# A change to a kernel

A Trainium2 kernel in raw Bass. Each change is traced through the code before it is run; then its result is given, and at the end why.

## The inputs

From the reference program:

~~~python
D_MODEL = 1024
BATCH = 1
SEQ = 128
DEPTH = 1
DEC_BATCH = 1
DEC_SEQ = 512
PAST_LEN = 128
GRID_W = 64
N_HEADS = 8
KV_HEADS = 2
HEAD_DIM = 128
Q_GROUP = N_HEADS // KV_HEADS
ATTN_WIDTH = N_HEADS * HEAD_DIM
KV_WIDTH = KV_HEADS * HEAD_DIM
WINDOW = 128
BLOCK = 128
ROPE_BASE = 10000.0
ROPE_AXIS_FREQS = HEAD_DIM // 4
LRU_WIDTH = 1024
LRU_BLOCKS = 8
LRU_BLOCK_W = LRU_WIDTH // LRU_BLOCKS
LRU_C = 8.0
CONV_W = 4
CONV_PAD_LEFT = 2
PEER_HEADS = 8
N_KEYS = 128
N_EXPERTS = N_KEYS * N_KEYS
PK_DIM = 256
PK_HALF = PK_DIM // 2
PEER_TOPK = 16
PEER_CHUNK = 128
NORM_EPS = 1e-6
NEG_INF = -1e30
IN_COLS = ATTN_WIDTH + 2 * KV_WIDTH + 2 * LRU_WIDTH + 2 * D_MODEL
IN_SPLITS = (ATTN_WIDTH,
             ATTN_WIDTH + KV_WIDTH,
             ATTN_WIDTH + 2 * KV_WIDTH,
             ATTN_WIDTH + 2 * KV_WIDTH + LRU_WIDTH,
             ATTN_WIDTH + 2 * KV_WIDTH + 2 * LRU_WIDTH,
             ATTN_WIDTH + 2 * KV_WIDTH + 2 * LRU_WIDTH + D_MODEL)
~~~

The reference program's inputs, by name, type and shape:

~~~text
x_prompt: float32 [1, 128, 1024]
x_sample: float32 [1, 512, 1024]
c: float32 [1, 1024]
cache_k: float32 [1, 1, 128, 2, 128]
cache_v: float32 [1, 1, 128, 2, 128]
state_h_fwd: float32 [1, 1, 1024]
state_h_bwd: float32 [1, 1, 1024]
c_ctx: float32 [1024]
norm_attn_g: float32 [1, 1024]
norm_ffn_g: float32 [1, 1024]
final_g: float32 [1024]
w_ada: float32 [1, 1024, 6144]
b_ada: float32 [1, 6144]
w_in: float32 [1, 1024, 5632]
attn_sink: float32 [1, 8]
conv_w: float32 [1, 4, 1024]
conv_b: float32 [1, 1024]
lru_w_a: float32 [1, 2, 8, 128, 128]
lru_b_a: float32 [1, 2, 1024]
lru_w_i: float32 [1, 2, 8, 128, 128]
lru_b_i: float32 [1, 2, 1024]
lru_lambda: float32 [1, 2, 1024]
w_attn_o: float32 [1, 1024, 1024]
w_rnn_o: float32 [1, 1024, 1024]
w_out: float32 [1, 1024, 1024]
peer_w_q: float32 [1, 1024, 2048]
peer_keys: float32 [1, 8, 2, 128, 128]
peer_u: float32 [1, 16384, 1024]
peer_v: float32 [1, 16384, 1024]
~~~

## The kernel

This version passes the check below. Parts that the changes do not touch are left out, as marked.

~~~python
from contextlib import ExitStack
import concourse.bass as bass
from concourse import mybir
ALU = mybir.AluOpType
ACT = mybir.ActivationFunctionType
AX_X = mybir.AxisListType.X
F32 = mybir.dt.float32
U32 = mybir.dt.uint32
P = 128
GELU_C = 0.044715
GELU_S = 0.7978845608028654
NEG_BIG = -3.0e38
class Chain:
    def __init__(self, eng, sem):
        self.eng, self.sem, self.n = eng, sem, 0
    def mark(self, ins):
        self.n += 1
        ins.then_inc(self.sem, 1)
        return self.n
    def wait(self, n=None):
        self.eng.wait_ge(self.sem, self.n if n is None else n)
    def link(self, ins):
        self.mark(ins)
        self.wait()
def hybrid_step(nc, ins, outs, ada_scratch):
    y_prompt, y_sample, new_k, new_v, new_hf, new_hb = outs
    D = ins["w_in"].shape[1]
    KD = D // P
    HD = ins["cache_k"].shape[-1]
    NKV = ins["cache_k"].shape[-2]
    NH = ins["attn_sink"].shape[-1]
    G = NH // NKV
    KVW = NKV * HD
    LB = ins["lru_w_a"].shape[2]
    HP = ins["peer_keys"].shape[1] * 2
    PH = HP // 2
    NKEY = ins["peer_keys"].shape[3]
    TOPK = 16
    SLOTS = PH * TOPK
    EPS = 1e-6
    SCALE = float(HD) ** -0.5
    TC = 256
# ... lines 43 to 49 left out
    NT = [n // P for n in TOK]
    CH0 = [0, NT[0]]
    NCH = sum(NT)
    PHASES = (0, 1)
    CTX = TOK[1]
# ... lines 55 to 150 left out
    WR = 4
# ... lines 152 to 155 left out
    tile(("keys",), ("keys", HP // 4 - 1))
# ... lines 157 to 189 left out
    slot = {key: i % WR for i, key in enumerate(tiles)}
    fill = {key: i // WR + 1 for i, key in enumerate(tiles)}
    def tile_source(key):
# ... lines 193 to 196 left out
        else:
            ph, what, i = (*key, 0)[:3]
            w_in = ins["w_in"][0]
            w, c = {
                "xr": (w_in, C_XR + i * P), "xg": (w_in, C_XG + i * P),
                "gr": (w_in, C_GR + i * P), "ga": (w_in, C_GA + i * P),
                "k": (w_in, C_K), "v": (w_in, C_V), "q": (w_in, C_Q + i * P),
                "ro": (ins["w_rnn_o"][0], i * P), "ao": (ins["w_attn_o"][0], i * P),
# ... lines 205 to 235 stand in the diff
        def sb(name, shape, dt=F32):
            return ctx.enter_context(nc.sbuf_tensor(name, shape, dt))
        def sem(name):
# ... lines 239 to 255 stand in the diff
        def wk(i, n=1):
            return work[:, i * N1:(i + n) * N1]
        xc = [wk(0), wk(1)]
        lt, la, le, lth, lti = ([wk(2 + 2 * i), wk(3 + 2 * i)] for i in range(5))
        sm_pair = [wk(4 * i, 4).rearrange("p (h n) -> p h n", h=G) for i in range(2)]
        pT = [wk(8), wk(9)]
        o_sb = [wk(10), wk(11)]
# ... lines 263 to 267 left out
        diag = work[:, 0:DIAGS * P].rearrange("p (i n) -> p i n", i=DIAGS)
        cut = wk(2)[:, 0:P]
        scores_now = [wk(2)[:, (1 + i) * P:(2 + i) * P] for i in range(2)]
        cand = wk(4, 4)
        hot = wk(8, 4)
# ... lines 273 to 275 left out
        x_all = sb("x_all", [P, NCH, D])
        h2_all = sb("h2_all", [P, NCH, D])
        ada_late = {2: h2_all[0:2, C1 + 1:C1 + 3, :], 5: h2_all[0:2, C1:C1 + 1, :]}
        attn = sb("attn", [P, NKV * (N1 + P) + (NT[1] + 1) * KVW + 2 * N1 + 7 * P])
        at_v = NKV * (N1 + P)
        at_cos = at_v + (NT[1] + 1) * KVW
        at_mask = at_cos + 2 * N1
        kT = attn[:, 0:at_v].rearrange("p (h n) -> p h n", h=NKV)
        v_sb = attn[:, at_v:at_cos].rearrange("p (t n) -> p t n", n=KVW)
# ... lines 285 to 291 stand in the diff
        mod_rows = sb("mod_rows", [4 * KD, P])
        mod_b = sb("mod_b", [P, 2, KD])
        mod_a = sb("mod_a", [P, 2, KD])
        gf_row = sb("gf_row", [P, 2, D])
        final_row = sb("final_row", [P, D])
        sink = sb("sink", [P, NH])
        silu_t = sb("silu_t", [P, 2 * KD])
# ... lines 299 to 307 left out
        eidx = sb("eidx", [P, NCH, SLOTS], U32)
        gw = sb("gw", [P, NCH, SLOTS])
        iota16 = sb("iota16", [P, TOPK])
        best = sb("best", [P, 3, SLOTS])
        pos = sb("pos", [P, 3, SLOTS], U32)
        sel = sb("sel", [P, 4, SLOTS])
        it_f = sb("it_f", [P, HP, TOPK])
        sred = sb("sred", [P, 2, PH])
        dots = sb("dots", [P, SLOTS])
        gel = sb("gel", [P, SLOTS])
        ring0_more = sb("ring0_more", [P, 2, D])
# ... lines 319 to 330 stand in the diff
        def ps(key):
            return psum[bank[key]]
        bank_full = [sem(f"bank_full{b}") for b in range(8)]
        bank_free = [sem(f"bank_free{b}") for b in range(8)]
        tile_full = [sem(f"tile_full{s}") for s in range(WR)]
        act_chain, dve_chain = sem("act_chain"), sem("dve_chain")
        act_stage, dve_stage, pe_stage = sem("act_stage"), sem("dve_stage"), sem("pe_stage")
        consts_in, vrows_in, kctx_in, bada_in, x_in, rows_in, final_in, lru_in = map(
            sem, ("consts_in", "vrows_in", "kctx_in", "bada_in", "x_in", "rows_in", "final_in", "lru_in"))
        ada_saved, mod_in = sem("ada_saved"), sem("mod_in")
        vcols_ready, silu_half, silu_ready, ada_ready = map(
            sem, ("vcols_ready", "silu_half", "silu_ready", "ada_ready"))
        lam_abs, lam_exp = sem("lam_abs"), sem("lam_exp")
# ... lines 344 to 349 left out
        neg_ready, prob_ready, o_part, o_ready, attn_ready = map(
            sem, ("neg_ready", "prob_ready", "o_part", "o_ready", "attn_ready"))
        pT_ready = [sem("pT_even_ready"), sem("pT_odd_ready")]
        pq_ready = sem("pq_ready")
        state_ready, state_turned = sem("state_ready"), sem("state_turned")
        soft_ready, route_ready = sem("soft_ready"), sem("route_ready")
        bestdiff = sem("bestdiff")
        row_in = [sem(f"row_in{r}") for r in range(RING)]
        row0_in = [sem(f"row0_in{r}") for r in range(RING0)]
        slot0_used, sums0_done = sem("slot0_used"), sem("sums0_done")
        row_used = {"vector": sem("vector_row_used"), "tensor": sem("tensor_row_used")}
        head_ready, score_ready, topk_done, tiles_left = map(
            sem, ("head_ready", "score_ready", "topk_done", "tiles_left"))
# ... lines 363 to 373 stand in the diff
            return NT[0] + t if ph == 0 else 2 * NT[0] + NT[1] + t
        o_units = [(ph, "o", q) for ph in PHASES for q in quads(ph)]
        ot_units = [(ph, "ot", q) for ph in PHASES for q in quads(ph)]
# ... lines 377 to 382 left out
        def _(sp_):
# ... lines 384 to 402 left out
                dst = keys_tile if key == ("keys",) else w_tile[slot[key]]
                sp_.dma_start(dst, tile_source(key)).then_inc(tile_full[slot[key]], 16)
            load_tile(("keys",))
# ... lines 406 to 436 left out
            for ph in PHASES:
                lo = tiles.index((0, "xr", 0)) + 1 if ph == 0 else tiles.index((1, "xr", 0))
                hi = tiles.index((1, "xr", 0)) if ph == 0 else len(tiles)
                for key in tiles[lo:hi]:
# ... lines 441 to 451 left out
                    if key == (ph, "out", 0):
# ... lines 453 to 455 left out
                        for row, c in ((gate_row, 2), (scale_row, 4), (shift_row, 3)):
                            sp_.dma_start(row, ada_scratch[ph, c * D:(c + 1) * D].partition_broadcast(P)).then_inc(rows_in, 16)
                        sp_.dma_start(ffn_row, ins["norm_ffn_g"][0].partition_broadcast(P)).then_inc(rows_in, 16)
                    load_tile(key)
                    if key == (0, "ga", 0):
                        sp_.wait_ge(v_ready, 2)
                        sp_.dma_start(new_k[0, 0].rearrange("s h d -> s (h d)"), ktok[:, :]).then_inc(saved, 16)
                        sp_.dma_start(new_v[0, 0].rearrange("s h d -> s (h d)"), v_sb[:, 0, :]).then_inc(saved, 16)
                        sp_.wait_ge(saved, 32)
            sp_.wait_ge(sums0_done, 1)
            sp_.dma_start(gf_row[:, 1, :], ada_scratch[1, 5 * D:6 * D].partition_broadcast(P)).then_inc(final_in, 16)
            sp_.dma_start(final_row[:, :], ins["final_g"].partition_broadcast(P)).then_inc(final_in, 16)
# ... lines 468 to 477 stand in the diff
            todo = list(order)
            stage = [0]
            def open_unit(key):
                assert todo.pop(0) == key, key
# ... lines 482 to 484 left out
            def close_unit(key, last):
                last.then_inc(bank_full[bank[key]], 1)
            def arrived(key):
                pe.wait_ge(tile_full[slot[key]], 16 * fill[key])
# ... lines 489 to 501 left out
            close_unit(("vcols",), nc.tensor.transpose(u[:, 0:P], vrows[:, :], ident[:, :]))
            arrived(("keys",))
            for i in range(HP // 4):
                u = open_unit(("keys", i))
                for k in range(4):
                    last = nc.tensor.transpose(u[:, k * P:(k + 1) * P], keys_tile[:, 4 * i + k, :], ident[:, :])
# ... lines 508 to 510 left out
            for kv in range(NKV):
                last = nc.tensor.transpose(u[:, kv * P:(kv + 1) * P], ktok[:, kv * P:(kv + 1) * P], ident[:, :])
# ... lines 513 to 515 left out
            def adaln(n):
                w = arrived(("ada", n))
                u = open_unit(("ada", n))
                for k in range(KD):
                    last = nc.tensor.matmul(u[0:2, 0:TC], cond[:, k, :], w[:, k, :], start=(k == 0), stop=(k == KD - 1))
# ... lines 521 to 527 left out
            for ph in PHASES:
                N = TOK[ph]
                def feature_unit(key, w, col, src, n=N):
                    u = open_unit(key)
                    for k in range(KD):
                        last = nc.tensor.matmul(u[:, 0:n], w[:, k, col:col + P], src[:, k, 0:n],
                                                start=(k == 0), stop=(k == KD - 1))
                    close_unit(key, last)
                def norm1(ph):
                    for t in range(NT[ph]):
                        pe.wait_ge(xn_ready, var1(ph, t) + 1)
                        for i in range(2):
                            u = open_unit((ph, "xt", t, i))
                            for k in range(4):
                                last = nc.tensor.transpose(u[:, k * P:(k + 1) * P],
# ... lines 543 to 620 left out
                def turn_values(i):
                    q = qs[i]
                    Q = NKV * CH0[ph] + i
# ... lines 624 to 630 left out
                for i, q in enumerate(qs):
                    n, kv = q
                    Q = NKV * CH0[ph] + i
# ... lines 634 to 640 left out
                    def values(h):
                        pe.wait_ge(pT_ready[h % 2], G // 2 * Q + h // 2 + 1)
                        for i_, b in enumerate(blocks):
                            last = nc.tensor.matmul(o[:, h * P:(h + 1) * P], pT[h % 2][:, i_ * P:(i_ + 1) * P],
# ... lines 645 to 650 left out
                    for h in range(G):
# ... lines 652 to 654 left out
                        for i_ in range(len(blocks)):
                            last = nc.tensor.transpose(u[:, i_ * P:(i_ + 1) * P],
# ... lines 657 to 672 left out
                def turn_h2(t):
                    pe.wait_ge(xn_ready, var2(ph, t) + 1)
                    for i in range(2):
                        u = open_unit((ph, "h2", t, i))
                        for k in range(4):
                            f = (4 * i + k) * P
                            last = nc.tensor.transpose(u[:, k * P:(k + 1) * P], h2_all[:, CH0[ph] + t, f:f + P], ident[:, :])
                        close_unit((ph, "h2", t, i), last)
                for t in range(NT[ph]):
                    for n in range(D // TC):
# ... lines 683 to 685 left out
                        for k in range(KD):
                            last = nc.tensor.matmul(u[:, 0:TC], mixT[:, k, t * P:(t + 1) * P], w[:, k, :],
# ... lines 688 to 695 left out
                def scores(hp):
                    pe.wait_ge(pq_ready, HP * ph + hp + 1)
                    u = open_unit((ph, "sc", hp))
                    for t in range(NT[ph]):
                        last = nc.tensor.matmul(u[:, t * P:(t + 1) * P], pq_sb[hp % 2][:, t * P:(t + 1) * P],
# ... lines 701 to 709 left out
                scores(HP - 1)
                if ph:
                    pe.drain().then_inc(tiles_left, 1)
                if ph == 0:
                    pe.wait_ge(state_ready, 2 * LB)
# ... lines 715 to 734 stand in the diff
            stage = [0]
            def full(key):
                act.wait_ge(bank_full[bank[key]], use[key])
                return ps(key)
            def end_stage():
                stage[0] += 1
                act.drain().then_inc(act_stage, 1)
                act.wait_ge(pe_stage, stage[0])
                act.wait_ge(dve_stage, stage[0])
            def run(out, in_, func, **kw):
                return nc.scalar.activation(out, in_, func, **kw)
# ... lines 746 to 753 left out
            chain.wait()
            act.drain().then_inc(bank_free[bank[("kctx",)]], 1)
            act.drain().then_inc(bank_free[bank[("vcols",)]], 1)
            end_stage()
            def soft(c):
                act.wait_ge(bestdiff, c + 1)
                run(best[:, 1, :], best[:, 1, :], ACT.Exp).then_inc(soft_ready, 1)
            def gelu_dots(c):
                act.wait_ge(dots_ready, c + 1)
                run(gel[:, :], dots[:, :], ACT.Square).then_inc(gsq_ready, 1)
                act.wait_ge(gcub_ready, c + 1)
# ... lines 765 to 774 stand in the diff
                def norm1(ph):
                    for t in range(NT[ph]):
                        v = var1(ph, t)
                        act.wait_ge(var_ready, v + 1)
                        run(nrm[:, v, 2:3], nrm[:, v, 1:2], ACT.Sqrt).then_inc(std_ready, 1)
                    for t in range(NT[ph]):
                        for i in range(2):
                            u = full((ph, "xt", t, i))
                            for k in range(4):
                                f = 4 * i + k
                                last = run(hT[:, f, t * P:(t + 1) * P], u[:, k * P:(k + 1) * P], ACT.Identity,
                                           scale=mod_a[:, ph, f:f + 1], bias=mod_b[:, ph, f:f + 1])
                            last.then_inc(bank_free[bank[(ph, "xt", t, i)]], 1)
# ... lines 788 to 849 left out
                def exps(i):
                    Q = NKV * CH0[ph] + i
# ... lines 852 to 860 left out
                for i, q in enumerate(qs):
                    n, kv = q
                    Q = NKV * CH0[ph] + i
# ... lines 864 to 902 left out
                for hp in range(HP):
# ... lines 904 to 907 left out
                    chain.link(run(pq_sb[hp % 2][:, 0:N], u[:, 0:N], ACT.Identity))
                    act.drain().then_inc(bank_free[bank[(ph, "pq", hp)]], 1)
                    act.drain().then_inc(pq_ready, 1)
                    if ph and hp:
                        spread(hp - 1)
                if ph:
                    spread(HP - 1)
# ... lines 915 to 946 stand in the diff
            chain = Chain(dve, dve_chain)
            link, mark = chain.link, chain.mark
            stage = [0]
# ... lines 950 to 952 left out
            def free(key):
                dve.drain().then_inc(bank_free[bank[key]], 1)
            def end_stage():
                stage[0] += 1
                dve.drain().then_inc(dve_stage, 1)
# ... lines 958 to 999 left out
            def add_bias(n):
# ... lines 1001 to 1004 left out
                else:
                    at, c = (C1, n - 5 * per_c) if n in ada_topk else (C1 + 1 + (n // per_c - 2), n % per_c)
# ... lines 1007 to 1021 left out
            def serve(n):
                for _ in range(n):
# ... lines 1024 to 1031 left out
                    else:
                        a_, w_ = acc0[s_ % 2], gw[:, 0, s_ - SLOTS:s_ - SLOTS + 1]
                        if s_ < SLOTS + 2:
                            V.tensor_scalar(a_, ring0[r], w_, None, ALU.mult).then_inc(slot0_used, 1)
                        else:
                            dve.wait_ge(slot0_used, RING0 + s_ - 1)
# ... lines 1038 to 1043 stand in the diff
                    if by[turn] != "vector":
                        continue
                    r = slot_of[turn]
                    if table == "u":
                        if c not in x_waited:
# ... lines 1049 to 1063 stand in the diff
                    serve(SLOTS)
                    dve.wait_ge(slot0_used, RING0 + SLOTS)
                    gelu0[0] = True
                dve.drain().then_inc(dots_ready, 1)
                dve.wait_ge(gsq_ready, c + 1)
                V.scalar_tensor_tensor(gel[:, :], gel[:, :], 1.0 / GELU_C, dots[:, :], ALU.add, ALU.mult)\
                    .then_inc(gcub_ready, 1)
                dve.wait_ge(gt_ready, c + 1)
                link(V.scalar_tensor_tensor(gel[:, :], gel[:, :], 1.0, dots[:, :], ALU.add, ALU.mult))
                link(V.scalar_tensor_tensor(gw[:, c, :], gw[:, c, :], 0.5, gel[:, :], ALU.mult, ALU.mult))
            def add_sums(c, acc_):
                x = x_all[:, c, :]
                link(V.tensor_tensor(acc_[0], acc_[0], acc_[1], ALU.add))
                link(V.tensor_tensor(acc_[0], acc_[0], gf_row[:, 0 if c < NT[0] else 1, :], ALU.mult))
                link(V.tensor_tensor(x, x, acc_[0], ALU.add))
            def final(c, scratch):
# ... lines 1080 to 1089 stand in the diff
                shape = [P, TOPK, TOPK]
                link(V.tensor_tensor(s.rearrange("p (i j) -> p i j", i=TOPK), tv[:, 0, :].unsqueeze(2).to_broadcast(shape),
                                     tv[:, 1, :].unsqueeze(1).to_broadcast(shape), ALU.add))
                v0, v1 = (best[:, 0, h * TOPK + 8 * i:h * TOPK + 8 * (i + 1)] for i in range(2))
                p0, p1 = (pos[:, 0, h * TOPK + 8 * i:h * TOPK + 8 * (i + 1)] for i in range(2))
# ... lines 1095 to 1104 left out
            def experts(c, h0, h1):
                nh = h1 - h0
                S = slice(h0 * TOPK, h1 * TOPK)
# ... lines 1108 to 1114 left out
                for s in range(2):
                    at = sel[:, s, S].rearrange("p (h k) -> p h k", h=nh)
# ... lines 1117 to 1120 left out
            def ids(c, h0, h1):
                S = slice(h0 * TOPK, h1 * TOPK)
# ... lines 1123 to 1140 left out
            def route(c, piece):
                if piece < PH:
                    for hp in (2 * piece, 2 * piece + 1):
                        topk(c - C1, hp, late2[:, hp, :] if c == C1 + 1 else late34[:, c - C1 - 2, hp, :])
                    best_sums(c, piece)
                    return
                if piece == PH:
                    best_diffs(c)
                h = 2 * (piece - PH)
                experts(c, h, h + 2)
                ids(c, h, h + 2)
                if piece == PIECES - 1:
                    routed(c)
            dve.wait_ge(x_in, 32)
            for ph in PHASES:
                N = TOK[ph]
# ... lines 1157 to 1264 left out
                def soft(q):
                    n = q[0]
                    kv = q[1]
                    Q = NKV * CH0[ph] + quads(ph).index(q)
                    W = P if ph == 0 else (min(n + 1, NT[ph] - 1) - max(n - 1, 0) + 2) * P
                    for h in range(G):
                        u = full((ph, "s", q, h))
                        sm = sm_pair[Q % 2]
                        if ph == 0:
                            mark(V.tensor_scalar(sm[:, h, 0:W], u[:, 0:W], SCALE, None, ALU.mult))
                        else:
                            m0 = 1 if n == 0 else 0 if n < NT[ph] - 1 else 4
                            mk = mask[:, m0:m0 + W // P, :].rearrange("p i n -> p (i n)")
                            mark(V.scalar_tensor_tensor(sm[:, h, 0:W], u[:, 0:W], SCALE, mk, ALU.mult, ALU.add))
                        free((ph, "s", q, h))
                    chain.wait()
                    link(V.tensor_reduce(q_max[:, Q, :], sm[:, :, 0:W], AX_X, ALU.max))
                    sk = sink[:, kv * G:(kv + 1) * G]
                    link(V.tensor_tensor(q_max[:, Q, :], q_max[:, Q, :], sk, ALU.max))
                    link(V.tensor_tensor(q_dif[:, Q, :], sk, q_max[:, Q, :], ALU.subtract))
                    link(V.tensor_scalar(q_neg[:, Q, :], q_max[:, Q, :], -1.0, None, ALU.mult))
                    dve.drain().then_inc(neg_ready, 1)
                soft(qs[0])
                for i, q in enumerate(qs):
                    Q = NKV * CH0[ph] + i
# ... lines 1290 to 1355 left out
                if ph == 0:
# ... lines 1357 to 1359 left out
                    dve.drain().then_inc(state_turned, 1)
                end_stage()
                if ph == 0:
# ... lines 1363 to 1409 stand in the diff
            def fetch(table, c, k, dst, landed):
                g.indirect_dma_start(dst, None, ins["peer_" + table][0],
                                     bass.IndirectOffsetOnAxis(ap=eidx[:, c, k:k + 1], axis=0)).then_inc(landed, 16)
            pool.wait_ge(head_ready, PH)
            for n in range(2 * SLOTS):
                r = n % RING0
                pool.wait_ge(slot0_used, n + 1)
                fetch("u" if n < SLOTS else "v", 0, n % SLOTS, ring0[r], row0_in[r])
            pool.wait_ge(slot0_used, RING0 + 2 * SLOTS)
            for turn, (table, c, k) in enumerate(turns):
                r, before = slot_of[turn], held_before[turn]
                if table == "u" and k % TOPK == 0:
# ... lines 1422 to 1427 stand in the diff
_INS = ['x_prompt', 'x_sample', 'c', 'cache_k', 'cache_v', 'state_h_fwd', 'state_h_bwd', 'c_ctx', 'norm_attn_g',
        'norm_ffn_g', 'final_g', 'w_ada', 'b_ada', 'w_in', 'attn_sink', 'conv_w', 'conv_b', 'lru_w_a', 'lru_b_a',
        'lru_w_i', 'lru_b_i', 'lru_lambda', 'w_attn_o', 'w_rnn_o', 'w_out', 'peer_w_q', 'peer_keys', 'peer_u',
        'peer_v']
_OUTS = [((1, 128, 1024), 'float32'), ((1, 512, 1024), 'float32'), ((1, 1, 128, 2, 128), 'float32'),
         ((1, 1, 128, 2, 128), 'float32'), ((1, 1, 1024), 'float32'), ((1, 1, 1024), 'float32')]
def _constants(np, tokens, head_dim, block, grid_w, topk):
    freqs = head_dim // 4
    rows = tokens // grid_w
# ... lines 1437 to 1442 left out
    before = np.where(k >= q, 0.0, -1e30).astype(np.float32)
    after = np.where(k <= q, 0.0, -1e30).astype(np.float32)
# ... lines 1445 to 1451 left out
def kernel(**inputs):
# ... lines 1453 to 1457 left out
    arrays, ins, outs = {}, {}, []
    given = {name: _np.ascontiguousarray(inputs[name]) for name in _INS}
    given.update(_constants(_np, 512, 128, 128, 64, 16))
    for name, a in given.items():
        arrays[f"in_{name}_dram"] = a
        ins[name] = nc.dram_tensor(f"in_{name}_dram", a.shape, _mybir.dt.from_np(a.dtype), kind="ExternalInput").ap()
    for i, (shape, dtype) in enumerate(_OUTS):
        dt = _mybir.dt.from_np(_np.dtype(dtype))
        outs.append(nc.dram_tensor(f"out_{i}_dram", shape, dt, kind="ExternalOutput").ap())
    scratch = nc.dram_tensor("ada_scratch", (2, 6144), _mybir.dt.float32, kind="Internal").ap()
# ... lines 1468 to 1470 left out
~~~

## The check

Each version is built for the chip and then run in the instruction-level simulator with its race detector on. The run must end, and the outputs must be finite and agree with the reference within bounds. A version can fail by a data race, a semaphore race, a deadlock, NaN or inf, wrong values, a read of memory that it has not written, or a refusal by the build. The simulator fills memory that was never written with NaN and refuses most reads of bytes that still belong to an earlier tile. The race detector takes semaphore waits and drains, with what follows from them, as order. Queue order serves between TensorE's matmuls and transposes, except in the row-tile case below; on another engine it does not order a compute instruction's write after an earlier compute instruction's read, whatever the distance. It also counts as data races, when nothing orders them, two engines on one PSUM bank and 32-partition quadrant, reads included; two matmuls from different row tiles of one tiling mode into one bank and quadrant; and two Pool instructions in which different Q7 cores both read or both write the same 16 partitions, the cores being counted from each operand's start partition. A wait on an engine's compute instruction covers its earlier compute instructions. Most reads of SBUF or PSUM bytes last written under another tensor's name are refused, padding included.

## Change 1, to the kernel above

~~~diff
--- before.py
+++ after.py
@@ -205,31 +205,54 @@
                 "out": (ins["w_out"][0], i * TC), "pq": (ins["peer_w_q"][0], i * P),
             }[what]
         return w.rearrange("(k p) n -> p k n", p=P)[:, :, c:c + TC]
-    RING = 18
+    RING = 17
     C1 = CH0[1]
-    steps = [[("u", C1)]] + [[("u", c + 1), ("v", c)] for c in range(C1, NCH - 1)] + [[("v", NCH - 1)]]
+    DENSE = (C1, C1 + 1)
+    C3, C4 = C1 + 2, C1 + 3
+    steps = [[("u", C1)], [("u", C1 + 1)], [("u", C3)], [("u", C4), ("v", C3)], [("v", C4)]]
     DIAGS = 4
-    SOFT_AT = 96
     PIECES = PH + 4
     EARLY_SLOTS, EARLY = 6, 36
     EARLY_ROWS = 2
+    BUILD = 4
+    HOTS = 2 * BUILD
+    BUILDS = SLOTS // BUILD
+    STAGE = 16
+    QI = NKEY // 4
+    V_SLOTS, V_FIRST = 5, 3
+    ALONE = 24
     turns = [(*step[n % len(step)], n // len(step)) for step in steps for n in range(len(step) * SLOTS)]
+    step_start = [sum(len(step) for step in steps[:i]) * SLOTS for i in range(len(steps))]
     taken = {"vector": 0, "tensor": 0}
     by, count_after = [], []
     for table, c, k in turns:
-        by.append("tensor" if table == "v" and (c < NCH - 1 or k % 2 == 0) else "vector")
+        by.append("tensor" if table == "v" and c == C4 and k >= ALONE and k % 2 == 0 else "vector")
         taken[by[-1]] += 1
         count_after.append(taken[by[-1]])
-    slot_of = [n % EARLY_SLOTS for n in range(EARLY)]
-    slot_of += [(EARLY_SLOTS + n) % RING for n in range(len(turns) - EARLY)]
-    held_before, fills, landings = [], [0] * RING, []
+    def open_slots(turn):
+        if turn < EARLY:
+            return range(EARLY_SLOTS)
+        if turn < step_start[2]:
+            return range(10)
+        if turn < step_start[3]:
+            return [*range(6), 10]
+        if turn < step_start[4] + ALONE:
+            return [*range(6), *range(10, RING)]
+        return range(RING)
+    slot_of, held_before, fills, landings = [], [], [0] * RING, []
     holder = [None] * RING
-    for n, r in enumerate(slot_of):
+    for n in range(len(turns)):
+        r = min(open_slots(n), key=lambda q: -1 if holder[q] is None else holder[q])
+        slot_of.append(r)
         held_before.append(holder[r])
         holder[r] = n
         fills[r] += 1
         landings.append(16 * fills[r])
     last_by_tensor = {c: k for (table, c, k), b in zip(turns, by) if b == "tensor"}
+    first_by_tensor = ALONE
+    sum_rows = {c: [n for n, (table, c_, k) in enumerate(turns) if table == "v" and c_ == c and by[n] == "vector"]
+                for c in (C3, C4)}
+    finals = [0, C3, *DENSE, C4]
     RING0 = 5
     assert NT[0] == 1
     with ExitStack() as ctx:
@@ -239,17 +262,19 @@
             return ctx.enter_context(nc.semaphore(name))
         N1 = TOK[1]
         TILE = KD * TC
-        big = sb("big", [P, WR * TILE + 2 * KD * N1])
-        w_tile = [big[:, s * TILE:(s + 1) * TILE].rearrange("p (k n) -> p k n", k=KD) for s in range(WR)]
-        keys_tile = big[:, slot[("keys",)] * TILE:(slot[("keys",)] + 1) * TILE].rearrange("p (i d) -> p i d", i=HP)
-        o_h = WR * TILE
+        o_h, o_w = 0, 2 * KD * N1
+        o_keys = o_w + WR * TILE
+        o_mix = o_keys + HP * NKEY
+        big = sb("big", [P, o_mix + KD * N1])
+        w_tile = [big[:, o_w + s * TILE:o_w + (s + 1) * TILE].rearrange("p (k n) -> p k n", k=KD) for s in range(WR)]
+        keys_tile = w_tile[slot[("keys",)]].rearrange("p k n -> p (k n)").rearrange("p (i d) -> p i d", i=HP)
         hT = big[:, o_h:o_h + KD * N1].rearrange("p (k n) -> p k n", k=KD)
         featT = big[:, o_h + KD * N1:o_h + 2 * KD * N1].rearrange("p (k n) -> p k n", k=KD)
-        mix_region = sb("mix_region", [P, KD * N1])
+        mix_region = big[:, o_mix:o_mix + KD * N1]
         mixT = mix_region[:, :].rearrange("p (k n) -> p k n", k=KD)
         lru_w = mix_region[:, :].rearrange("p (w n e) -> p w n e", w=4, n=LB)
-        top_v = mix_region[:, 0:4 * HP * TOPK].rearrange("p (t h k) -> p t h k", t=4, h=HP)
-        top_i = mix_region[:, 4 * HP * TOPK:8 * HP * TOPK].bitcast(U32).rearrange("p (t h k) -> p t h k", t=4, h=HP)
+        top_v = mix_region[:, 2 * D:2 * D + 4 * HP * TOPK].rearrange("p (t h k) -> p t h k", t=4, h=HP)
+        top_i = mix_region[:, 2 * D + 4 * HP * TOPK:2 * D + 8 * HP * TOPK].bitcast(U32).rearrange("p (t h k) -> p t h k", t=4, h=HP)
         acc = [mix_region[:, (2 + i) * D:(3 + i) * D] for i in range(2)]
         assert 8 * HP * TOPK <= 2 * D
         work = sb("work", [P, 12 * N1])
@@ -285,7 +310,7 @@
         cos_sb, sin_sb = attn[:, at_cos:at_cos + N1], attn[:, at_cos + N1:at_mask]
         mask = attn[:, at_mask:at_mask + 7 * P].rearrange("p (i n) -> p i n", n=P)
         ktok = sb("ktok", [P, KVW])
-        keysT = sb("keysT", [P, HP, NKEY])
+        keysT = big[:, o_keys:o_keys + HP * NKEY].rearrange("p (i n) -> p i n", i=HP)
         ident = sb("ident", [P, P])
         vrows = sb("vrows", [P, P])
         vcols = sb("vcols", [P, P])
@@ -319,12 +344,31 @@
         ring0 = [h2_all[:, c, :] for c in range(C1 + 1, NCH)] + [ring0_more[:, i, :] for i in range(2)]
         assert len(ring0) == RING0
         acc0 = [gf_row[:, 1, :], final_row[:, :]]
+        late2 = mix_region[:, 0:2 * D].rearrange("p (h n) -> p h n", h=HP)
+        late34 = big[:, o_h:o_h + KD * N1].rearrange("p (t h n) -> p t h n", t=2, h=HP)
         ring = [attn[:, i * D:(i + 1) * D] for i in range(4)] + [ring0_more[:, i, :] for i in range(2)]
-        ring += [big[:, i * D:(i + 1) * D] for i in range(WR * TILE // D)]
-        ring += [big[:, o_h + KD * N1 + i * D:o_h + KD * N1 + (i + 1) * D] for i in range(KD * N1 // D)]
+        ring += [big[:, o_w + (4 + i) * D:o_w + (5 + i) * D] for i in range(4)]
+        ring += [h2_all[:, C3, :]]
+        ring += [big[:, o_h + (2 + i) * D:o_h + (3 + i) * D] for i in range(2)]
+        ring += [cand[:, i * D:(i + 1) * D] for i in range(2)] + [hot[:, i * D:(i + 1) * D] for i in range(2)]
         assert len(ring) == RING
-        late2 = mix_region[:, 2 * D:4 * D].rearrange("p (h n) -> p h n", h=HP)
-        late34 = big[:, o_h:o_h + KD * N1].rearrange("p (t h n) -> p t h n", t=2, h=HP)
+        o_W = o_h + KD * N1
+        HALF = 2 * QI * P
+        dense_w = {c: big[:, o_W + i * HALF:o_W + (i + 1) * HALF].rearrange("p (q t i) -> p q t i", q=2, i=QI)
+             for i, c in enumerate(DENSE)}
+        assert o_W + 2 * HALF == o_mix + 2 * D
+        sums_sb = {c: big[:, o_W + i * D:o_W + (i + 1) * D] for i, c in enumerate(DENSE)}
+        w_later = nc.dram_tensor("w_later", (len(DENSE), 2, P, QI * P), F32, kind="Internal").ap()
+        out_stage = [h2_all[:, i, :].rearrange("p (q t i) -> p q t i", q=2, i=QI) for i in range(2)]
+        v_tile = [h2_all[:, C1 + 1, :]] + [big[:, o_h + i * D:o_h + (i + 1) * D] for i in range(2)]
+        v_tile += [h2_all[:, i, :] for i in range(2)]
+        assert len(v_tile) == V_SLOTS
+        hot_a = [wk(1 + 2 * (t // BUILD))[:, t % BUILD * P:(t % BUILD + 1) * P] for t in range(HOTS)]
+        hot_b = [gf_row[:, 0, t * P:(t + 1) * P] for t in range(HOTS)]
+        a_rest = attn[:, 4 * D:4 * D + 3 * P]
+        ids_T = {C1: [a_rest[:, i * P:(i + 1) * P] for i in range(3)],
+                 C1 + 1: [ktok[:, 0:P], ktok[:, P:2 * P], vrows[:, :]]}
+        iota128 = vcols
         low = [ctx.enter_context(nc.psum_tensor(f"bank{b}", [P, 512], F32)) for b in range(4)]
         x_psum = [ctx.enter_context(nc.psum_tensor(f"pair{i}", [P, D], F32)) for i in range(2)]
         psum = low + [x_psum[i][:, j * 512:(j + 1) * 512] for i in range(2) for j in range(2)]
@@ -363,11 +407,18 @@
         gw_ready, diag_ready = sem("gw_ready"), sem("diag_ready")
         sums_full, sums_free = sem("sums_full"), sem("sums_free")
         x_ready = sem("x_ready")
+        ids_split, ids_turned, ids_ready = map(sem, ("ids_split", "ids_turned", "ids_ready"))
+        hot_ready, w_full, w_moved = map(sem, ("hot_ready", "w_full", "w_moved"))
+        w_saved = [sem(f"w_saved{i}") for i in range(2)]
+        w_back = [sem(f"w_back{q}") for q in range(2)]
+        v_in = [sem(f"v_in{r}") for r in range(V_SLOTS)]
+        v_used = sem("v_used")
         dots_ready, gsq_ready, gcub_ready, gt_ready = map(sem, ("dots_ready", "gsq_ready", "gcub_ready", "gt_ready"))
         fvar_ready, fstd_ready, y_ready = sem("fvar_ready"), sem("fstd_ready"), sem("y_ready")
         saved = sem("saved")
         block = ctx.enter_context(nc.Block())
         V_C, V_G, V_LAM, V_BA, V_BI, V_CW, V_CB, V_SF = 0, 16, 24, 40, 56, 72, 104, 112
+        x_at = {c: x_psum[1 if c == C4 else c % 2] for c in range(C1, NCH)}
         def var1(ph, t):
             return t if ph == 0 else 2 * NT[0] + t
         def var2(ph, t):
@@ -468,10 +519,40 @@
             sp_.wait_ge(state_turned, 1)
             sp_.dma_start(new_hf[0, 0].rearrange("(r x) -> r x", x=P), state_out[0:LB, :]).then_inc(saved, 16)
             sp_.dma_start(new_hb[0, 0].rearrange("(r x) -> r x", x=P), state_out[LB:2 * LB, :]).then_inc(saved, 16)
-            for c in range(NCH):
+            def store(i):
+                c = finals[i]
                 dst = y_prompt[0, c * P:(c + 1) * P, :] if c < NT[0] else y_sample[0, (c - NT[0]) * P:(c - NT[0] + 1) * P, :]
-                sp_.wait_ge(y_ready, c + 1)
+                sp_.wait_ge(y_ready, i + 1)
                 sp_.dma_start(dst, x_all[:, c, :]).then_inc(saved, 16)
+            def save_later(i, g):
+                sp_.wait_ge(w_moved, BUILDS * i + (g + 1) * STAGE // BUILD)
+                sp_.dma_start(w_later[i, :, :, g * STAGE * QI:(g + 1) * STAGE * QI].rearrange("q p x -> p q x"),
+                              out_stage[g % 2].rearrange("p q t i -> p q (t i)")).then_inc(w_saved[g % 2], 16)
+            def load_v(n):
+                if n >= V_SLOTS:
+                    sp_.wait_ge(v_used, n - V_SLOTS + 1)
+                sp_.dma_start(v_tile[n % V_SLOTS], ins["peer_v"][0, n * P:(n + 1) * P, :]).then_inc(v_in[n % V_SLOTS], 16)
+            store(0)
+            groups = SLOTS // STAGE
+            for g in range(groups):
+                save_later(0, g)
+            sp_.wait_ge(x_ready, 2 * len(DENSE))
+            sp_.wait_ge(head_ready, PH * C4)
+            for n in range(V_FIRST):
+                load_v(n)
+            for g in range(groups):
+                save_later(1, g)
+            for w in w_saved:
+                sp_.wait_ge(w, 16 * groups)
+            for n in range(V_FIRST, NKEY):
+                load_v(n)
+                for q in range(2):
+                    if n == (q + 1) * QI + V_SLOTS:
+                        sp_.wait_ge(v_used, (q + 1) * QI)
+                        for i, c in enumerate(DENSE):
+                            sp_.dma_start(dense_w[c][:, q, :, :].rearrange("p t i -> p (t i)"), w_later[i, q]).then_inc(w_back[q], 16)
+            for i in range(1, NCH):
+                store(i)
             sp_.wait_ge(saved, 16 * (4 + NCH))
         @block.tensor
         def _(pe):
@@ -715,20 +796,46 @@
                     u = open_unit(("state",))
                     close_unit(("state",), nc.tensor.transpose(u[0:2 * LB, 0:P], state[:, :], ident[:, :]))
                 end_stage()
+            for i, c in enumerate(DENSE):
+                pe.wait_ge(ids_split, i + 1)
+                for n, src in enumerate((sel[:, 0, :], sel[:, 1, :], gw[:, c, :])):
+                    last = nc.tensor.transpose(psum[0][:, n * P:(n + 1) * P], src, ident[:, :])
+                last.then_inc(ids_turned, 1)
+                for m in range(BUILDS):
+                    b = BUILDS * i + m
+                    pe.wait_ge(hot_ready, b + 1)
+                    if b >= 2:
+                        pe.wait_ge(w_moved, b - 1)
+                    for t in range(BUILD):
+                        at = (b * BUILD + t) % HOTS
+                        last = nc.tensor.matmul(psum[2 + b % 2][:, t * P:(t + 1) * P], hot_b[at], hot_a[at],
+                                                start=True, stop=True)
+                    last.then_inc(w_full, 1)
+            pe.wait_ge(w_moved, len(DENSE) * BUILDS)
+            for n in range(NKEY):
+                q, r = n // QI, n % V_SLOTS
+                if q >= 2 and n % QI == 0:
+                    pe.wait_ge(w_back[q - 2], 16 * len(DENSE))
+                pe.wait_ge(v_in[r], 16 * (n // V_SLOTS + 1))
+                for c in DENSE:
+                    for h in range(2):
+                        last = nc.tensor.matmul(psum[2 * (c % 2) + h][:, :], dense_w[c][:, q % 2, :, n % QI],
+                                                v_tile[r][:, h * 512:(h + 1) * 512], start=(n == 0), stop=(n == NKEY - 1))
+                last.then_inc(v_used, 1)
+            pe.drain().then_inc(sums_full, 1)
+            pe.wait_ge(sums_free, 1)
             for turn, (table, c, k) in enumerate(turns):
                 if by[turn] != "tensor":
                     continue
                 r, n = slot_of[turn], count_after[turn]
-                if k == 0 and c - C1 >= 2:
-                    pe.wait_ge(sums_free, c - C1 - 1)
                 pe.wait_ge(diag_ready, n)
                 pe.wait_ge(row_in[r], landings[turn])
                 for i in range(2):
-                    last = nc.tensor.matmul(psum[2 * (c % 2) + i][:, :], diag[:, (n - 1) % DIAGS, :],
-                                            ring[r][:, i * 512:(i + 1) * 512], start=(k == 0), stop=(k == last_by_tensor[c]))
+                    last = nc.tensor.matmul(psum[i][:, :], diag[:, (n - 1) % DIAGS, :],
+                                            ring[r][:, i * 512:(i + 1) * 512], start=(k == first_by_tensor),
+                                            stop=(k == last_by_tensor[c]))
                 last.then_inc(row_used["tensor"], 1)
-                if k == last_by_tensor[c]:
-                    pe.drain().then_inc(sums_full, 1)
+            pe.drain().then_inc(sums_full, 1)
         @block.scalar
         def _(act):
             chain = Chain(act, act_chain)
@@ -765,10 +872,10 @@
                 run(gel[:, :], gel[:, :], ACT.Tanh, scale=GELU_C * GELU_S).then_inc(gt_ready, 1)
             def spread_x(c):
                 for i in range(2):
-                    run(x_psum[c % 2][:, i * 512:(i + 1) * 512], h2_all[:, c, i * 512:(i + 1) * 512], ACT.Identity)\
+                    run(x_at[c][:, i * 512:(i + 1) * 512], h2_all[:, c, i * 512:(i + 1) * 512], ACT.Identity)\
                         .then_inc(x_ready, 1)
             def final(c):
-                act.wait_ge(fvar_ready, c + 1)
+                act.wait_ge(fvar_ready, finals.index(c) + 1)
                 run(nrm[:, 2 * NCH + c, 2:3], nrm[:, 2 * NCH + c, 1:2], ACT.Sqrt).then_inc(fstd_ready, 1)
             for ph in PHASES:
                 N = TOK[ph]
@@ -915,32 +1022,57 @@
                 end_stage()
                 if ph == 0:
                     soft(0)
-            def diags(c, k0, k1):
-                for turn, (table, c_, k) in enumerate(turns):
-                    if by[turn] != "tensor" or c_ != c or not k0 <= k < k1:
+            def diags():
+                for turn, (table, c, k) in enumerate(turns):
+                    if by[turn] != "tensor":
                         continue
                     n = count_after[turn] - 1
                     if n >= DIAGS:
                         act.wait_ge(row_used["tensor"], n - DIAGS + 1)
                     run(diag[:, n % DIAGS, :], ident[:, :], ACT.Identity, scale=gw[:, c, k:k + 1]).then_inc(diag_ready, 1)
+            def spread_ids(i):
+                act.wait_ge(ids_turned, i + 1)
+                T = ids_T[DENSE[i]]
+                for n in range(3):
+                    last = run(T[n], psum[0][:, n * P:(n + 1) * P], ACT.Identity)
+                last.then_inc(ids_ready, 1)
+            def move_weights(i):
+                for m in range(BUILDS):
+                    b, t0 = BUILDS * i + m, m * BUILD
+                    g = b // (STAGE // BUILD)
+                    act.wait_ge(w_full, b + 1)
+                    if g >= 2 and t0 % STAGE == 0:
+                        act.wait_ge(w_saved[g % 2], 16 * (g // 2))
+                    built = psum[2 + b % 2][:, :].rearrange("p (t q i) -> p q t i", t=BUILD, i=QI)
+                    run(dense_w[DENSE[i]][:, :, t0:t0 + BUILD, :], built[:, 0:2, :, :], ACT.Identity)
+                    run(out_stage[g % 2][:, :, t0 % STAGE:t0 % STAGE + BUILD, :], built[:, 2:4, :, :], ACT.Identity)\
+                        .then_inc(w_moved, 1)
             soft(C1)
-            for step in steps:
-                v_chunk = [c for table, c in step if table == "v"]
-                u_chunk = [c for table, c in step if table == "u"]
-                for c in v_chunk:
-                    act.wait_ge(gw_ready, c - C1 + 1)
-                    diags(c, 0, SOFT_AT)
-                if u_chunk and u_chunk[0] + 1 < NCH:
-                    spread_x(u_chunk[0] + 1)
-                    soft(u_chunk[0] + 1)
-                for c in v_chunk:
-                    diags(c, SOFT_AT, SLOTS)
-                for c in u_chunk:
-                    gelu_dots(c)
-                if step is steps[0]:
-                    final(0)
-                for c in v_chunk:
-                    final(c)
+            spread_x(C1 + 1)
+            soft(C1 + 1)
+            gelu_dots(C1)
+            final(0)
+            spread_x(C3)
+            spread_ids(0)
+            move_weights(0)
+            soft(C3)
+            gelu_dots(C1 + 1)
+            spread_ids(1)
+            move_weights(1)
+            soft(C4)
+            gelu_dots(C3)
+            spread_x(C4)
+            gelu_dots(C4)
+            act.wait_ge(sums_full, 1)
+            for c in DENSE:
+                for h in range(2):
+                    last = run(sums_sb[c][:, h * 512:(h + 1) * 512], psum[2 * (c % 2) + h][:, :], ACT.Identity)
+            last.then_inc(sums_free, 1)
+            for c in finals[1:-1]:
+                final(c)
+            act.wait_ge(gw_ready, C4 - C1 + 1)
+            diags()
+            final(C4)
         @block.vector
         def _(dve):
             V = nc.vector
@@ -1038,6 +1170,7 @@
                             V.scalar_tensor_tensor(a_, ring0[r], w_, a_, ALU.mult, ALU.add).then_inc(slot0_used, 1)
                     served[0] += 1
             next_turn, x_waited = [0], []
+            row_sums = {C3: acc, C4: [x_psum[i][:, :] for i in range(2)]}
             def rows(n):
                 for turn in range(next_turn[0], next_turn[0] + n):
                     table, c, k = turns[turn]
@@ -1049,15 +1182,19 @@
                             x_waited.append(c)
                             dve.wait_ge(x_ready, 2 * (c - C1 + 1))
                         dve.wait_ge(row_in[r], landings[turn])
-                        V.tensor_tensor_reduce(ring[r], ring[r], x_psum[c % 2][:, :], 1.0, 0.0, ALU.mult, ALU.add,
+                        V.tensor_tensor_reduce(ring[r], ring[r], x_at[c][:, :], 1.0, 0.0, ALU.mult, ALU.add,
                                                dots[:, k:k + 1]).then_inc(row_used["vector"], 1)
                     else:
-                        a_ = acc[k // 2 % 2]
-                        if k >= 4:
-                            dve.wait_ge(row_used["vector"], count_after[turn - 4])
+                        i = sum_rows[c].index(turn)
+                        a_ = row_sums[c][i % 2]
+                        if i >= 2:
+                            dve.wait_ge(row_used["vector"], count_after[sum_rows[c][i - 2]])
                         dve.wait_ge(row_in[r], landings[turn])
-                        V.scalar_tensor_tensor(a_, ring[r], gw[:, c, k:k + 1], a_, ALU.mult, ALU.add)\
-                            .then_inc(row_used["vector"], 1)
+                        if i < 2:
+                            V.tensor_scalar(a_, ring[r], gw[:, c, k:k + 1], None, ALU.mult).then_inc(row_used["vector"], 1)
+                        else:
+                            V.scalar_tensor_tensor(a_, ring[r], gw[:, c, k:k + 1], a_, ALU.mult, ALU.add)\
+                                .then_inc(row_used["vector"], 1)
                 next_turn[0] += n
             def gelu_dots(c):
                 if c == 0:
@@ -1080,10 +1217,10 @@
                 x, v = x_all[:, c, :], 2 * NCH + c
                 variance(v, x, scratch)
                 dve.drain().then_inc(fvar_ready, 1)
-                dve.wait_ge(fstd_ready, c + 1)
+                dve.wait_ge(fstd_ready, finals.index(c) + 1)
                 r = inverse_root(v)
                 V.scalar_tensor_tensor(x, x, r, final_row[:, :], ALU.mult, ALU.mult).then_inc(y_ready, 1)
-                dve.wait_ge(y_ready, c + 1)
+                dve.wait_ge(y_ready, finals.index(c) + 1)
             def best_sums(c, h):
                 s = cand[:, h * TOPK * TOPK:(h + 1) * TOPK * TOPK]
                 tv = top_v[:, max(c - C1, 0), 2 * h:2 * h + 2, :]
@@ -1363,47 +1500,86 @@
                     routed(0)
                     dve.drain().then_inc(slot0_used, RING0)
                     served[0] = 0
+            def split_ids(c):
+                if c == C1:
+                    link(V.scalar_tensor_tensor(iota128[:, :].rearrange("p (a b) -> p a b", b=TOPK),
+                                                iota16[:, 0:P // TOPK].unsqueeze(2).to_broadcast([P, P // TOPK, TOPK]),
+                                                float(TOPK), iota16[:, :].unsqueeze(1).to_broadcast([P, P // TOPK, TOPK]),
+                                                ALU.mult, ALU.add))
+                link(V.tensor_scalar(pos[:, 1, :], eidx[:, c, :], 7, None, ALU.logical_shift_right))
+                link(V.tensor_scalar(pos[:, 2, :], eidx[:, c, :], NKEY - 1, None, ALU.bitwise_and))
+                link(V.tensor_copy(sel[:, 0:2, :], pos[:, 1:3, :]))
+                dve.drain().then_inc(ids_split, 1)
+            def one_hots(i, m):
+                b = BUILDS * i + m
+                hi, lo, weight = ids_T[DENSE[i]]
+                if m == 0:
+                    dve.wait_ge(ids_ready, i + 1)
+                if b >= 2:
+                    dve.wait_ge(w_full, b - 1)
+                for t in range(m * BUILD, (m + 1) * BUILD):
+                    V.tensor_scalar(hot_a[t % HOTS], iota128[:, :], hi[:, t:t + 1], weight[:, t:t + 1], ALU.is_equal, ALU.mult)
+                    last = V.tensor_scalar(hot_b[t % HOTS], iota128[:, :], lo[:, t:t + 1], None, ALU.is_equal)
+                last.then_inc(hot_ready, 1)
             def add_peer(c):
-                dve.wait_ge(sums_full, c - C1 + 1)
-                halves = [slice(i * 512, (i + 1) * 512) for i in range(2)]
-                if c == NCH - 1:
-                    dve.wait_ge(row_used["vector"], count_after[-1])
-                    for i, h in enumerate(halves):
-                        link(V.tensor_tensor(acc[0][:, h], psum[2 * (c % 2) + i][:, :], acc[0][:, h], ALU.add))
-                    add_sums(c, acc)
-                else:
-                    for i, h in enumerate(halves):
-                        mark(V.tensor_tensor(acc[0][:, h], psum[2 * (c % 2) + i][:, :], gf_row[:, 1, h], ALU.mult))
-                    chain.wait()
-                    dve.drain().then_inc(sums_free, 1)
-                    link(V.tensor_tensor(x_all[:, c, :], x_all[:, c, :], acc[0], ALU.add))
+                dve.wait_ge(sums_full, 2)
+                link(V.tensor_copy(acc[0], x_psum[0][:, :]))
+                link(V.tensor_tensor(acc[1], x_psum[1][:, :], acc[0], ALU.add))
+                for i, h in enumerate([slice(i * 512, (i + 1) * 512) for i in range(2)]):
+                    link(V.tensor_tensor(acc[0][:, h], psum[i][:, :], acc[1][:, h], ALU.add))
+                x = x_all[:, c, :]
+                link(V.tensor_tensor(acc[0], acc[0], gf_row[:, 1, :], ALU.mult))
+                link(V.tensor_tensor(x, x, acc[0], ALU.add))
+            def add_dense(c):
+                link(V.tensor_tensor(sums_sb[c], sums_sb[c], gf_row[:, 1, :], ALU.mult))
+                link(V.tensor_tensor(x_all[:, c, :], x_all[:, c, :], sums_sb[c], ALU.add))
+            def share(total, i, n):
+                return total * (i + 1) // n - total * i // n
+            def step_end(c):
+                dve.wait_ge(row_used["vector"], count_after[max(n for n in range(next_turn[0]) if turns[n][:2] == ("u", c))])
+                gelu_dots(c)
+                dve.drain().then_inc(gw_ready, 1)
             routed(C1)
-            first = 0
-            for step in steps:
-                n_turns = len(step) * SLOTS
-                if step is steps[-1]:
-                    for a_ in acc:
-                        link(V.memset(a_, 0.0))
-                left = n_turns - (next_turn[0] - first)
-                if step[0][0] == "u" and step[0][1] + 1 < NCH:
-                    for piece in range(PIECES):
-                        route(step[0][1] + 1, piece)
-                        rows(left * (piece + 1) // PIECES - left * piece // PIECES)
-                else:
-                    rows(left)
-                first += n_turns
-                for table, c in step:
-                    if table == "u":
-                        dve.wait_ge(row_used["vector"], count_after[first - len(step)])
-                        gelu_dots(c)
-                        dve.drain().then_inc(gw_ready, 1)
-                if step is steps[0]:
-                    dve.wait_ge(final_in, 48)
-                    final(0, hot[:, 0:D])
-                for table, c in step:
-                    if table == "v":
-                        add_peer(c)
-                        final(c, acc[1])
+            left = SLOTS - next_turn[0]
+            for piece in range(PIECES):
+                route(C1 + 1, piece)
+                rows(share(left, piece, PIECES))
+            step_end(C1)
+            dve.wait_ge(final_in, 48)
+            final(0, hot[:, 0:D])
+            split_ids(C1)
+            for piece in range(PIECES):
+                route(C3, piece)
+                n_rows, n_hots = share(SLOTS, piece, PIECES), share(BUILDS, piece, PH) if piece < PH else 0
+                for m in range(n_hots):
+                    one_hots(0, BUILDS * piece // PH + m)
+                    rows(share(n_rows, m, n_hots))
+                if not n_hots:
+                    rows(n_rows)
+            step_end(C1 + 1)
+            split_ids(C1 + 1)
+            for m in range(BUILDS):
+                one_hots(1, m)
+                rows(m % 2)
+            left = SLOTS - BUILDS // 2
+            for piece in range(PIECES):
+                route(C4, piece)
+                rows(share(left, piece, PIECES))
+            step_end(C3)
+            rows(2 * SLOTS)
+            step_end(C4)
+            rows(ALONE)
+            dve.wait_ge(row_used["vector"], count_after[step_start[4] - 1])
+            add_sums(C3, acc)
+            final(C3, acc[1])
+            dve.wait_ge(sums_free, 1)
+            for c in DENSE:
+                add_dense(c)
+                final(c, acc[1])
+            rows(SLOTS - ALONE)
+            dve.wait_ge(row_used["vector"], count_after[sum_rows[C4][-1]])
+            add_peer(C4)
+            final(C4, acc[1])
         @block.gpsimd
         def _(pool):
             g = nc.gpsimd
@@ -1422,6 +1598,12 @@
                     pool.wait_ge(head_ready, PH * c + k // TOPK + 1)
                 if turn == EARLY:
                     pool.wait_ge(tiles_left, 1)
+                if turn == step_start[2]:
+                    pool.wait_ge(x_ready, 2 * (C3 - C1 + 1))
+                if turn == step_start[3]:
+                    pool.wait_ge(head_ready, PH * NCH)
+                if turn == step_start[4] + ALONE:
+                    pool.wait_ge(sums_full, 1)
                 if before is not None:
                     pool.wait_ge(row_used[by[before]], count_after[before])
                 fetch(table, c, k, ring[r], row_in[r])
~~~

### Trace

1. Hunks in diff order.
 - Scheduling tables: `RING` 17, five steps, `open_slots`, `slot_of`, `sum_rows`, `finals`.
 - SBUF layout: `big` takes in `keysT` and `mix_region`; `top_v`/`top_i` swap halves with `late2`.
 - New views: `ring`, `dense_w`, `sums_sb`, `out_stage`, `v_tile`, `hot_a`/`hot_b`, `ids_T`, `iota128`; DRAM `w_later`.
 - New semaphores; `x_at`.
 - SP: stores in `finals` order, `save_later`, `load_v`, `w_back`.
 - PE: id transposes (bank 0), builds (banks 2, 3), dense sums (banks 0-3), C4 diagonal matmuls (banks 0, 1).
 - ACT: `spread_ids`, `move_weights`, new order.
 - DVE: `rows`, `split_ids`, `one_hots`, `add_dense`, `add_peer`, new order.
 - Pool: three waits.

2. Space. Old: 16384 + 4096 + 2048 = 22528 floats. New `big`: 8192 + 8192 + 2048 + 4096 = 22528. No growth; the names merge into `big`, so readers and writers share a name.

3. Map of `big`: hT 0-4096, featT 4096-8192, tiles 8192-16384, keysT 16384-18432, late2 18432-20480, top_v/top_i and `acc` 20480-22528. `dense_w[1]` is 4096-12288, `dense_w[2]` 12288-20480, matching the assert. Ring 6-9 is 12288-16384, ring 11-12 is 2048-4096, `v_tile` 1-2 is 0-2048.

4. Does ACT fill `dense_w[2]` over live ring rows 6-9 or late2? Turns below 256 use those rows. `move_weights(1)` follows `gelu_dots(C1 + 1)`, which waits `dots_ready` 3 behind a DVE drain, after the last C2 row and after `route(C1+1)` read late2. Turns 256-663 exclude 6-9; turn 664 waits `sums_full` 1, a PE drain after the last dense read. Ordered. `dense_w[1]` touches no ring row.

5. The other ring rows. Row 10 is `h2_all[:, C3]`, first fetched at turn 256 after `x_ready` 6, so ACT has read it. Rows 11-16 start at turn 384 behind `head_ready` 40, so late34's C4 half, the `cand` uses in `best_sums` and the `hot` uses in `experts` are past. The bodies of `ids` and `routed` are left out; the printed calls put only `routed(C4)` after the last heads.

6. Builds. b=0: DVE writes hots 0-3 and raises `hot_ready` 1; PE writes bank 2; ACT waits `w_full` 1. b=2: DVE waits `w_full` 1 before reusing hots 0-3, and PE waits `w_moved` 1 before bank 2. b=63: waits are 62 and 62. `w_moved` sits on the second of two ACT reads and, a wait covering earlier ones, covers both. No PE/ACT overlap in banks 2 and 3. `hot_a` is wk(1) and wk(3), clear of diag wk(0) and scores wk(2). `hot_b` is `gf_row[:, 0]`, read only for chunk 0, whose sums precede `sums0_done` and hence `final_in` 48.

7. Are ids overwritten under PE? `sel` is next rewritten by `experts` at piece 8, but `one_hots(i, 0)` waits `ids_ready` first, which implies the transposes. Bank 0 is rewritten for i=1 after `hot_ready`, which follows `ids_ready` 1. `ids_T` for C1 is attn 4096-4480, exactly past ring row 3; the other set has its own tensors.

8. Values. Output [lo, hi] per token, hi = 32q + i, expert = 128·hi + lo by shift 7 and mask 127. `built` viewed as p q t i matches `dense_w` [P, 2, 4, 32]. `dense_w[c][:, q%2, :, n%32]` is [lo, token], and `v_tile` holds rows 128n + lo. The product is right; duplicate experts add. `iota128` is 16·a + b over existing `iota16`.

9. Staging. g=2 waits `w_saved[0]` 16, g=8 waits 64, g=15 waits `w_saved[1]` 112. Each gets 8 increments, and the final wait 16·8 = 128 matches. One DMA is in flight per semaphore, because the next needs `w_moved` past ACT's wait. The Trainium skill's DMA page says only the full count means landed; the reloads of `w_later` stand after both full counts.

10. V tiles. Loads 0-2 follow `x_ready` 4 (h2 chunk 2 read) and `head_ready` 32 (late34 C3 half read). Loads 3 and 4 use `out_stage` after both `w_saved` waits. n=5 waits `v_used` 1, n=127 waits 123. At n=37 `v_used` 32 frees half 0; `w_back[0]` 32 counts both DMAs before PE n=64. At n=69 `v_used` 64 frees half 1 for PE n=96. Is there a cycle? `load_v(68)` needs `v_used` 64, which needs no reload; `load_v(69)` needs 65, whose `w_back[0]` was issued at 37.

11. PSUM pairs. C1 pair 1, C2 pair 0, C3 pair 1, C4 pair 1. `spread_x(C3)` follows `dots_ready` 2 and `spread_x(C4)` follows `dots_ready` 4, so DVE has drained. C4's row sums use both pairs from turn 640, after `step_end(C4)` with its drain. DVE writes fp32 there, with one PSUM tensor input per instruction, as the skill's PSUM page requires; `add_peer` copies pair 0 to SBUF before adding pair 1.

12. `rows` sums: i=0, 1 initialise, i=2 waits the count of i=0, the same accumulator. C3's start after `route(C4)` and `step_end(C3)`, so top_v/top_i are dead. Turn 639 is v C3 k=127 on vector, and its wait covers both accumulators. C4 tensor turns are k=24, 26, ..., 126; start at 24, stop at 126. Banks 0 and 1 are reused only after `sums_free`, and that increment follows all four ACT reads.

13. Deadlock. ACT: soft C1, x C2, soft C2, gelu C1, final 0, x C3, ids and moves 0, soft C3, gelu C2, ids and moves 1, soft C4, gelu C3, x C4, gelu C4, sums, finals 3, 1, 2, diags, final 4. DVE produces in the same order: all 32 builds of C1 lie in pieces 0-7, before `best_diffs(C3)` at piece 8. Row totals: 128, 128, 16+112, 256, 24, 104 = 768 with the early ones in `left`. `gw_ready` reaches 4. SP saves C1's stages before waiting `head_ready` 32, and no earlier DVE step needs V tiles. `finals` indices agree among `fvar_ready`, `fstd_ready` and `y_ready`.

14. `sums_sb` overwrites bytes last read by PE and written by the `w_back` DMAs; ACT waits `sums_full` 1, whose PE drain follows both. DVE reads after `sums_free`.

15. No fault followed from any step. The riskiest new access is ACT's fill of `dense_w[2]` over ring rows 6-9 and late2, closed by `act.wait_ge(dots_ready, c + 1)` together with `open_slots` and Pool's `sums_full` wait. What remains open is left-out lines that may use wk(1), wk(3) or `vcols` late. The forecast is a pass.

Verdict before the run: it passes the check (chance of passing: 80 in 100).

### Result

The version passed the check. It also gave the right result on a Trainium2 chip.

## Why change 1 passed

A near version failed with a semaphore race:

~~~text
SemaphoreRace: Activation (I-6196) waits for semaphore $209 w_saved >= 16, which can be met by SP (I-336) (incremented it to 16) and also by SP (I-338) (incremented it to 32): on hardware the wait may pass after either.
~~~

From that version to this one:

~~~diff
--- before.py
+++ after.py
@@ -409,5 +409,6 @@
         x_ready = sem("x_ready")
         ids_split, ids_turned, ids_ready = map(sem, ("ids_split", "ids_turned", "ids_ready"))
-        hot_ready, w_full, w_moved, w_saved = map(sem, ("hot_ready", "w_full", "w_moved", "w_saved"))
+        hot_ready, w_full, w_moved = map(sem, ("hot_ready", "w_full", "w_moved"))
+        w_saved = [sem(f"w_saved{i}") for i in range(2)]
         w_back = [sem(f"w_back{q}") for q in range(2)]
         v_in = [sem(f"v_in{r}") for r in range(V_SLOTS)]
@@ -527,5 +528,5 @@
                 sp_.wait_ge(w_moved, BUILDS * i + (g + 1) * STAGE // BUILD)
                 sp_.dma_start(w_later[i, :, :, g * STAGE * QI:(g + 1) * STAGE * QI].rearrange("q p x -> p q x"),
-                              out_stage[g % 2].rearrange("p q t i -> p q (t i)")).then_inc(w_saved, 16)
+                              out_stage[g % 2].rearrange("p q t i -> p q (t i)")).then_inc(w_saved[g % 2], 16)
             def load_v(n):
                 if n >= V_SLOTS:
@@ -542,5 +543,6 @@
             for g in range(groups):
                 save_later(1, g)
-            sp_.wait_ge(w_saved, 16 * 2 * groups)
+            for w in w_saved:
+                sp_.wait_ge(w, 16 * groups)
             for n in range(V_FIRST, NKEY):
                 load_v(n)
@@ -1041,5 +1043,5 @@
                     act.wait_ge(w_full, b + 1)
                     if g >= 2 and t0 % STAGE == 0:
-                        act.wait_ge(w_saved, 16 * (g - 1))
+                        act.wait_ge(w_saved[g % 2], 16 * (g // 2))
                     built = psum[2 + b % 2][:, :].rearrange("p (t q i) -> p q t i", t=BUILD, i=QI)
                     run(dense_w[DENSE[i]][:, :, t0:t0 + BUILD, :], built[:, 0:2, :, :], ACT.Identity)
~~~

The most breakable place is ACT's reuse of the two `out_stage` buffers while SP's DMAs still read them. SP issues the save of group 0 at `w_moved` 4 and of group 1 at 8, without waiting for the first DMA to complete. ACT reaches group 2 with `w_moved` at 8, so both may be in flight.

In the near version both add 16 to one `w_saved`, and ACT waits for `16 * (g - 1)` = 16. The message says this wait "can be met by SP (I-336)" and "also by SP (I-338)". It does not name groups; likely these are saves 0 and 1. Meeting it by the wrong DMA would let ACT overwrite `out_stage[0]` under save 0.

Here `.then_inc(w_saved[g % 2], 16)` and `act.wait_ge(w_saved[g % 2], 16 * (g // 2))` give each buffer its own count. Save g+2 needs `w_moved` from group g+2. ACT raises that only after its wait for save g, so each semaphore has one DMA in flight: g=2 waits 16, g=8 waits 64, g=15 waits 112.

The rule is in the message and in the Trainium skill's DMA page: up to 16 engines finish independently, so two in-flight DMAs on one semaphore can fill each other's count; one semaphore per in-flight slot. The near version on a chip: not run.

The trace in hindsight. The forecast was right. Step 9 decided it: "One DMA is in flight per semaphore, because the next needs `w_moved` past ACT's wait." Its values 16, 64, 112 and 128 recount correctly, as do the 768 rows, 52 tensor turns of C4, and the 22528 floats of `big`.

Step 15 named the `dense_w[2]` fill as riskiest, while the near failure lay in staging. Steps 5 and 6 leaned on left-out bodies: `ids`, `routed`, and where `sums0_done` is raised. The pass settles for this run the open doubt about late uses of wk(1), wk(3) and `vcols`.

To carry over. When a change adds DMAs out of alternating staging buffers, count how many can be in flight on each semaphore when the writer waits. If a later DMA can be issued both before the wait on an earlier one and before that earlier one has completed, and the wait is to be for the earlier one alone, give each buffer its own semaphore and wait for that buffer's full count.
